# A change to a kernel

A Trainium2 kernel in raw Bass. Each change is traced through the code before it is run; then its result is given, and at the end why.

## The inputs

From the reference program:

~~~python
D_MODEL = 1024
BATCH = 1
SEQ = 2048
DEPTH = 1
CHUNK = 64
WINDOW = 128
WINDOW_CHUNKS = WINDOW // CHUNK
N_Q_HEADS = 8
N_KV_HEADS = 2
Q_PER_KV = N_Q_HEADS // N_KV_HEADS
HEAD_DIM = 64
ATTN_WIDTH = N_Q_HEADS * HEAD_DIM
KV_WIDTH = N_KV_HEADS * HEAD_DIM
SSM_WIDTH = D_MODEL // 2
SSM_GROUP = 16
SSM_GROUPS = SSM_WIDTH // SSM_GROUP
SSM_STATE = 64
DT_MIN = 1e-3
DT_MAX = 1e-1
N_BRANCHES = 2
IN_WIDTH = ATTN_WIDTH + 2 * KV_WIDTH + SSM_WIDTH + N_BRANCHES * D_MODEL
D_FF = 2816
CONV_WIDTH = 3
REL_BUCKETS = 32
REL_MAX_DIST = 128
RMS_EPS = 1e-6
NEG_INF = -1e30
kernel_name = "hybrid_swa_sink_s5_convffn_block"
~~~

The reference program's inputs, by name, type and shape:

~~~text
x: float32 [1, 2048, 1024]
w_in: float32 [1, 1024, 3328]
attn_sinks: float32 [1, 8]
w_attn_branch: float32 [1, 512, 1024]
lam_re: float32 [1, 32, 64]
lam_im: float32 [1, 32, 64]
log_dt: float32 [1, 32]
ssm_b_re: float32 [1, 32, 64, 16]
ssm_b_im: float32 [1, 32, 64, 16]
ssm_c_re: float32 [1, 32, 16, 64]
ssm_c_im: float32 [1, 32, 16, 64]
ssm_d: float32 [1, 512]
w_glu: float32 [1, 512, 512]
b_glu: float32 [1, 512]
w_ssm_branch: float32 [1, 512, 1024]
w_out: float32 [1, 1024, 1024]
rel_bias: float32 [32, 8]
norm_mix: float32 [1, 1024]
norm_ffn: float32 [1, 1024]
w_up: float32 [1, 1024, 5632]
conv_w: float32 [1, 3, 5632]
conv_b: float32 [1, 5632]
w_down: float32 [1, 2816, 1024]
norm_final: float32 [1024]
~~~

## The kernel

This version passes the check below. Parts that the changes do not touch are left out, as marked.

~~~python
from contextlib import ExitStack
import numpy as np
import concourse.bass as bass
from concourse import mybir
F32 = mybir.dt.float32
F32R = mybir.dt.float32r
I32 = mybir.dt.int32
BF16 = mybir.dt.bfloat16
ALU = mybir.AluOpType
ACT = mybir.ActivationFunctionType
AX = mybir.AxisListType
P = 128
SEQ, D = 2048, 1024
T = 1024
BLOCKS = SEQ // T
HALF = 512
TT = T // P
KD = D // P
HD, QH = 64, 8
CH = 64
SW, SG, SC, SS = 512, 32, 16, 64
STEP = 8
PAIRS = SG // 2
# ... lines 24 to 27 left out
NREL = 3 * CH - 1
EPS = 1e-6
MASKED = -1e30
N_IN, N_GATE, N_GLU, N_AB, N_OUT = 10, 2 * KD, 2, KD, KD
# ... lines 32 to 38 left out
U_TABLES = 12
# ... lines 40 to 46 left out
TB_W, TB_C, TB_T, TB_V, TB_N = 0, 256, 512, 768, 1280
# ... lines 48 to 56 left out
def shape_constants():
    rel = np.arange(NREL) - (2 * CH - 1)
    onehot = (rel_bucket(rel)[None, :] == np.arange(32)[:, None]).astype(np.float32)
    eye = np.eye(P, dtype=np.float32)
    return onehot, eye
def build(nc, A):
    with ExitStack() as ctx:
        base_t = ctx.enter_context(nc.sbuf_tensor("arena", [P, ARENA // 4], F32))
        base = nc.sbuf_base - ARENA
        assert base >= 0 and base_t is not None
        def at(name, kib, shape, dt=F32):
            return nc.alloc_sbuf_tensor_at(name, [P] + shape, dt, offset=base + int(kib * K))
        def sem(name):
            return ctx.enter_context(nc.semaphore(name))
        def wait(eng, s, v):
            if not isinstance(v, int) or v > 0:
                eng.wait_ge(s, v)
        act_hi = at("act_hi", 0, [KD, T], F32R)
        act_lo = at("act_lo", 32, [KD, T], F32R)
        attn_hi = at("attn_hi", 64, [4, T], F32R)
        attn_lo = at("attn_lo", 80, [4, T], F32R)
        xres = at("xres", 64, [TT, D])
        xin = at("xin", 96, [TT, D])
        uT = at("uT", 96, [4, T])
        logit = [at(f"logit{i}", 112 + 4 * i, [8, P]) for i in range(2)]
        probT = [at(f"probT{i}", 120 + 4 * i, [8, P]) for i in range(2)]
        ytok = at("ytok", 112, [STEP, SW])
        ybr_hi = at("ybr_hi", 96, [4, T], F32R)
        ybr_lo = at("ybr_lo", 112, [4, T], F32R)
        qT = at("qT", 128, [T // CH, 4, CH])
        kT = at("kT", 144, [CH + T])
        v_odd = at("v_odd", 148.5, [TT, P])
        v_even = at("v_even", 152.5, [TT + 1, P])
        vT = at("vT", 112, [T])
        ustep = at("ustep", 128, [SG, STEP, SC])
        s5s = [144, 152, 96]
        ssT = [at(f"ssT{i}", s5s[i], [2, P]) for i in range(3)]
        s_rot = [at(f"s_rot{i}", s5s[i] + 1, [2, P]) for i in range(3)]
        s_tmp = [at(f"s_tmp{i}", s5s[i] + 2, [2, P]) for i in range(3)]
        s_scan = [at(f"s_scan{i}", s5s[i] + 3, [2, P]) for i in range(3)]
# ... lines 97 to 102 left out
        yT_hi = at("yT_hi", 144, [4, T], F32R)
        yT_lo = at("yT_lo", 160, [4, T], F32R)
        glu_s = [at(f"glu_s{i}", 128 + 2 * i, [HALF]) for i in range(2)]
        glu_y = [at(f"glu_y{i}", 132 + 2 * i, [HALF]) for i in range(2)]
        sig = [at(f"sig{i}", a, [T]) for i, a in enumerate((136, 140, 128, 132))]
# ... lines 108 to 122 left out
        pre = [at(f"pre{i}", 80 + 4.5 * i, [T + 2]) for i in range(2)]
        zc = [[at(f"z{n}{i}", 64 + 8 * n + 4 * i, [T]) for i in range(2)] for n in range(2)]
# ... lines 125 to 133 left out
        def keep(name, shape, dt=F32):
# ... lines 135 to 137 left out
            assert kept[0] * K <= ARENA
            return t
        ident = keep("ident", [P])
        kprev = keep("kprev", [CH])
        vprev = keep("vprev", [P])
        halo = keep("halo", [FT, 2, 2])
        convp = keep("convp", [FT, 2, 4])
# ... lines 145 to 148 left out
        gain = keep("gain", [KD])
        bglu = keep("bglu", [4])
        sink = keep("sink", [2, 2, 2])
        stat_x, stat_f, stat_o = ({n: keep(f"{n}_{which}", [TT]) for n in ("ssq", "var", "std", "rstd", "nt1", "nt2")}
# ... lines 153 to 162 left out
        ps = ctx.enter_context(nc.psum_tensor("ps", [P, 8, HALF], F32))
        raw_in = [sem(f"raw_loaded{i}") for i in range(2)]
        raw_free = [sem(f"raw_free{i}") for i in range(2)]
        hi_made = sem("w_hi_made")
# ... lines 167 to 172 stand in the diff
        set_evac = sem("setup_evacuated")
        s5_in = sem("s5_inputs_loaded")
        set_zero = sem("tables_zeroed")
        bias_st = sem("bias_table_stored")
# ... lines 177 to 185 left out
        sq_x, sq_f, sq_o = sem("x_squares_summed"), sem("ffn_squares_summed"), sem("out_squares_summed")
        var_x, var_f, var_o = sem("x_variance_ready"), sem("ffn_variance_ready"), sem("out_variance_ready")
        std_x, std_f, std_o = sem("x_std_ready"), sem("ffn_std_ready"), sem("out_std_ready")
# ... lines 189 to 192 left out
        proj_done = sem("projection_first_half_done")
        proj_evac = sem("projection_half_out")
# ... lines 195 to 264 left out
        chain_v = sem("dve_order")
# ... lines 266 to 298 left out
        def out_parts(blk):
            return 1 + sum(len(tail_parts(b)) for b in range(blk)) + blk
        FFN_PARTS = [(0, 4), (4, 6), (6, 7), (7, 8)]
# ... lines 302 to 313 left out
        def x_half(blk, h):
            return xnext[:, :, :] if blk and h == 0 else xin[:, 4 * h:4 * h + 4, :]
        class Order:
# ... lines 317 to 321 left out
            def settle(self, eng):
                eng.wait_ge(self.sem, self.n if self.reg is None else self.reg * self.per + self.n)
            def link(self, eng, ins):
                self.mark(ins)
                self.settle(eng)
            def enter(self, reg, per):
                self.reg, self.per, self.start = reg, per, self.n
            def leave(self, iters):
                assert self.n - self.start == self.per, (self.n - self.start, self.per)
# ... lines 331 to 338 left out
        def bc(ap, shape):
            return ap.to_broadcast(shape)
        def place(first, *named):
            out = []
            for name, shape in named:
                out.append(at("set_" + name, first, shape))
                first += (int(np.prod(shape)) * 4 + 31) // 32 * 32 / K
            return out
        per, vec, powers = [PAIRS], [PAIRS, SC], [PAIRS, STEP + 1]
        tcs, = place(64, ("tcs", [PAIRS, 2, NCH]))
        wt, = place(64, ("wt", [PAIRS, 2, P]))
        t_a, t_b = place(80, ("t_a", [PAIRS * STEP * SC]), ("t_b", [PAIRS * STEP * SC]))
        kmat, = place(80, ("kmat", [PAIRS, 2, P]))
        wsr, wsi = place(96, ("wsr", [PAIRS, STEP, SC]), ("wsi", [PAIRS, STEP, SC]))
        cpr, bbr, bbi = place(116, ("cpr", [PAIRS, STEP + 1, SC]), ("bbr", vec), ("bbi", vec))
        bre, bim, cre, cim = place(148.5, ("bre", vec), ("bim", vec), ("cre", vec), ("cim", vec))
        pwr, pwi, rvr, rvi, lamr, lami, ldt = place(
            152.5, ("pwr", powers), ("pwi", powers), ("rvr", [PAIRS, STEP]), ("rvi", [PAIRS, STEP]),
            ("lamr", per), ("lami", per), ("ldt", per))
        short = ("dt", "lrdt", "mag", "th", "k", "r", "half", "sh", "abr", "abi", "nr", "den", "rden", "cfr", "cfi", "e")
        sm = dict(zip(short, place(155, *((n, per) for n in short))))
        e2 = at("set_e2", 156, per, I32)
        long_ = ("sn", "cs", "t1", "t2", "q1r", "q1i", "q2r", "q2i")
        sm.update(zip(long_, place(157, *((n, per) for n in long_))))
        dskip, = place(157.5, ("dskip", [SG, SC]))
        cpi, = place(160, ("cpi", [PAIRS, STEP + 1, SC]))
# ... lines 365 to 377 stand in the diff
        def _(sp):
            def load(n, b, unit):
                wait(sp, raw_free[b], n)
                src = A["wu"][bass.ds(unit, 1)].rearrange("u p n -> (u p) n")
                sp.dma_start(w_raw[b][:, :], src).then_inc(raw_in[b], 16)
            def store_state_output():
                sp.wait_ge(set_dve, 5)
                for g in range(2):
                    rows = slice(SS * g, SS * g + SS)
                    for ri, cp in enumerate((cpr, cpi)):
                        lo = TB_V + ri * 256 + g * P
                        sp.dma_start(A["tables"][:, rows, lo:lo + P].rearrange("g p n -> p g n"),
                                      cp[rows, :, 1:, :].rearrange("p a t c -> p a (t c)")).then_inc(v_st, 16)
            def store_first_order():
                sp.wait_ge(set_dve, 6)
                sp.wait_ge(set_zero, 16 * 5)
                for g in range(2):
                    for s in range(STEP):
                        lo = TB_T + g * P + s * SC
                        sp.dma_start(A["tables"][:, s * SC:(s + 1) * SC, lo:TB_T + g * P + P].rearrange("g p n -> p g n"),
                                      kmat[0:SC, :, g, 0:P - s * SC]).then_inc(set_out, 16)
            def load_pair(i, c):
                for n in range(2):
                    src = A["wu"][bass.ds(i * 4 + (U_UP + 2 * c + n), 1)].rearrange("u p n -> (u p) n")
                    sp.dma_start(pair_raw[c % 2][n][:, :, :].rearrange("p k n -> p (k n)"), src).then_inc(pair_in[c % 2], 16)
            def store_ff(blk, i, c):
                sp.wait_ge(ff_done, i * 2 + (blk * FT + c + 1))
                dst = A["ff"][bass.ds(i * 2 + c, 1)].rearrange("u p t -> (u p) t")
                sp.dma_start(dst, zc[0][c % 2][:, :]).then_inc(ff_st[c % 2], 16)
            def load_down(blk, i, c, k0):
                sp.wait_ge(raw_free[c % 2], i * 2 + (blk * (UNITS // 2) + U_FFN // 2 + c // 2))
                src = A["wu"][bass.ds(i * 4 + (U_DN + c - k0), 1)].rearrange("u p n -> (u p) n")
                sp.dma_start(w_raw[c % 2][:, :], src).then_inc(raw_in[c % 2], 16)
            def load_ff(blk, i, c, p):
                if not isinstance(i, int) or c >= 4:
                    sp.wait_ge(ff_ready, i * 4 + (blk * ITEMS + c - 3))
                src = A["ff"][bass.ds(i * 4 + (c - p * FT), 1)].rearrange("u p t -> (u p) t")[:, p * HALF:(p + 1) * HALF]
                sp.dma_start(ff_raw[c % 4], src).then_inc(ffr_in[c % 4], 16)
            def ffn_traffic(blk):
                x2 = A["x2"].rearrange("(n p) d -> p n d", p=P)
# ... lines 418 to 449 left out
                for k in range(4, 8):
# ... lines 451 to 454 left out
                    if k == 7:
# ... lines 456 to 460 left out
                        if blk + 1 < BLOCKS:
                            load_x(sp, blk + 1)
# ... lines 463 to 469 left out
                with sp.Fori(6, 11) as i:
                    for c in range(4):
                        load_down(blk, i, c, FT)
# ... lines 473 to 483 stand in the diff
                    for g in range(2):
                        rows = slice(SS * g, SS * g + SS)
                        for ri in range(2):
# ... lines 487 to 493 stand in the diff
                    store_first_order()
                first = U_TABLES // 2 + 1 if blk == 0 else 0
                with sp.Fori(first, U_FFN // 2) as i:
                    for b in range(2):
                        load(i + blk * (UNITS // 2), b, i * 2 + b)
                ffn_traffic(blk)
            sp.wait_ge(set_zero, 16 * 5)
            sp.wait_ge(bias_st, 16)
# ... lines 502 to 505 left out
        def _(pool):
# ... lines 507 to 510 left out
            def split(n_slot, n_all, b, hi, lo):
                pool.wait_ge(raw_in[b], n_slot * 16 + 16)
                pool.sem_inc(apart, 1)
                nc.gpsimd.tensor_copy(hi, w_raw[b][:, :]).then_inc(hi_made, 1)
                pool.wait_ge(hi_made, n_all + 1)
                nc.gpsimd.tensor_tensor(lo, w_raw[b][:, :], f(hi), ALU.subtract).then_inc(w_ready, 1)
# ... lines 517 to 522 left out
            for blk in range(BLOCKS):
# ... lines 524 to 539 left out
                def half(j, i, c):
# ... lines 541 to 559 left out
                half(W12, 0, 1)
                def period(i, c):
                    here = isinstance(i, int)
                    if not here or c:
                        half(W22, i, c)
                    if not here or c + 1 < FT:
                        half(S1, i, c + 1)
                        half(S2, i, c + 1)
                    if not here or c + 2 < FT:
                        half(W11, i, c + 2)
                        half(W12, i, c + 2)
                    if not here or c + 1 < FT:
                        half(S3, i, c + 1)
                        half(S4, i, c + 1)
# ... lines 574 to 594 left out
        def _(act):
            order = Order(chain_a)
            def copy(out, in_, s=None, n=1, **kw):
                ins = nc.scalar.activation(out, in_, kw.pop("func", ACT.Identity), **kw)
# ... lines 599 to 623 stand in the diff
                act.wait_ge(set_zero, 16 * 5)
                for hp in range(2):
                    src = heads[hp][:, CH - 1:CH - 1 + CH * (NREL - 1)].rearrange("g (q r) -> q g r", q=CH)
                    rows = slice(CH * hp, CH * hp + CH)
                    act.dma_start(bias[rows, 2, :, :], src[:, :, 0:2 * CH]).then_inc(bias_in, 16)
                    act.dma_start(bias[rows, 1, :, 0:CH], src[:, :, CH:2 * CH]).then_inc(bias_in, 16)
                    act.dma_start(bias[rows, 1, :, CH:], src[:, :, 0:CH]).then_inc(bias_in, 16)
                    if blk == 0:
                        act.dma_start(bias[rows, 0, :, 0:CH], src[:, :, CH:2 * CH]).then_inc(bias_in, 16)
            def store_phases():
                act.wait_ge(set_dve, 3)
                act.dma_start(A["tables"][:, :, TB_C:TB_T].rearrange("g p n -> p g n"),
                              tcs[:, :, :, :].rearrange("p a b n -> p a (b n)")).then_inc(set_out, 16)
            def state_input():
                act.wait_ge(set_out, 16)
                for j in range(8):
                    act.wait_ge(set_pe, 1 + j + 1)
                    copy(wt[:, 2 * j:2 * j + 2].rearrange("p a b n -> p (a b n)"), ps[:, 2 + j % 4, :], set_evac, 1)
                act.wait_ge(set_evac, 9)
                act.dma_start(A["tables"][:, :, TB_W:TB_C].rearrange("g p n -> p g n"),
                              wt[:, :, :, :].rearrange("p a b n -> p a (b n)")).then_inc(set_out, 16)
            def first_order():
                for j in range(4):
                    act.wait_ge(set_pe, 9 + j + 1)
                    for g in range(2):
                        copy(kmat[0:SC, 4 * j:4 * j + 4, g, :], ps[0:SC, 4 + 2 * (j % 2) + g, :].rearrange("p (a n) -> p a n", a=4),
                             set_evac if g else None)
            def square(src, stat, i, sq, count):
                wait(act, sq, count - 1)
                nc.scalar.activation(junk[i % 2][:, :].bitcast(BF16), src, ACT.Square,
                                     accum_out=stat["ssq"][:, i:i + 1]).then_inc(sq, 1)
            def root(stat, var, std, count, lo, hi):
                act.wait_ge(var, count)
                copy(stat["std"][:, lo:hi], stat["var"][:, lo:hi], std, 1, func=ACT.Sqrt)
            def transposed_hi(blk, h):
                for n in range(8 * h, 8 * h + 8):
# ... lines 660 to 669 stand in the diff
                act.wait_ge(dn_evac, blk * TT + i + 1)
                square(xres[:, i, :], stat_o, i, sq_o, blk * TT + i)
            def store_out(blk, i):
                act.wait_ge(o_ready, blk * TT + i + 1)
# ... lines 674 to 687 stand in the diff
                    dst = (qT[:, 8 * h:8 * h + 8, u, :] if u < 4 else kT[:, CH + h * HALF:CH + (h + 1) * HALF] if u == 4
                           else vT[:, cols] if u == 5 else uT[:, u - 6, cols])
                    act.wait_ge(*((s_used, blk * U_OUT + proj_unit(n) + 1) if h else (proj_done, blk * N_IN + u + 1)))
                    src = ps[:, h, :].rearrange("p (a q) -> p a q", q=CH) if u < 4 else ps[:, h, :]
                    copy(dst, src, proj_evac, 1)
# ... lines 693 to 704 stand in the diff
                        load_bias(blk)
                        if blk == 0:
                            store_phases()
                gates = A["gates"]
# ... lines 709 to 711 left out
                def gate_out(n):
# ... lines 713 to 715 left out
                    copy(stage[h][:, :], ps[:, h, :], gate_evac, 1)
# ... lines 717 to 723 left out
                def sigmoid(t):
                    act.wait_ge(sig_in[t % 4], 16 * (blk * 4 + t // 4 + 1))
                    copy(sig[t % 4][:, :], sig[t % 4][:, :], sig_ready, 1, func=ACT.Sigmoid)
# ... lines 727 to 735 stand in the diff
                    act.wait_ge(vtr_done, blk * 2 + j + 1)
                    src = ps[:, 6 + j, :].rearrange("p (t n) -> p t n", t=4)
                    copy(v_odd[:, 4 * j:4 * j + 4, :], src)
                    copy(v_even[0:CH, 4 * j:4 * j + 4, :], src[0:CH])
                    order.mark(copy(v_even[CH:, 4 * j + 1:4 * j + 5, :], src[CH:]))
                order.settle(act)
                copy(kprev[:, :], kT[:, T:T + CH])
                copy(vprev[CH:, :], v_even[CH:, TT, :], kv_ready, 1)
                for n in range(15 if blk == 0 else 12, 20):
                    proj_out(n)
                if blk == 0:
                    first_order()
                def attn_out_hi(i):
# ... lines 749 to 754 left out
                    copy(attn_hi[:, :, i * P:(i + 1) * P].rearrange("p j (a q) -> p j a q", a=2), src, ah_done, 1)
                def load_rec(n):
                    act.dma_start(tbl_r[n % NR][:, :], A["tables"][n][:, 0:N_REC]).then_inc(rec_in[n % NR], 16)
                def load_outp(n):
                    act.dma_start(tbl_o[n % NO][:, :], A["tables"][n][:, TB_T:]).then_inc(outp_in[n % NO], 16)
                def steps_out(lo, hi):
                    for s in range(lo, hi):
                        act.wait_ge(utr_done, blk * STEP + s + 1)
                        copy(ustep[:, :, s, :], ps[:, 4 + s % 2, :].rearrange("p (g c) -> p g c", g=SG), ustep_ready, 1)
                for i in range(TT + 2):
                    if 1 <= i <= TT:
# ... lines 766 to 771 left out
                        copy(esk[b][:, :], dif[b][:, :], exp_done, 1, func=ACT.Exp)
# ... lines 773 to 853 left out
                act.dma_start(gffn[:, :], bc(A["norm_ffn"], [P, D])).then_inc(gffn_in, 16)
                def ffn_root(p):
                    lo, hi = FFN_PARTS[p]
# ... lines 857 to 962 left out
                act.dma_start(gfin[:, :], bc(A["norm_final"], [P, D])).then_inc(gfin_in, 16)
                with act.Fori(1, 4) as i:
                    for c in range(4):
                        down_hi(i, c)
# ... lines 967 to 973 stand in the diff
                down_hi(0, 23)
                out_square(blk, 3)
                down_hi(0, 24)
                down_hi(0, 25)
                root(stat_o, var_o, std_o, out_parts(blk), 0, 4)
# ... lines 979 to 985 left out
                if blk + 1 == BLOCKS:
                    for i in range(4, TT):
                        out_square(blk, i)
                        root(stat_o, var_o, std_o, out_parts(blk) + i - 3, i, i + 1)
# ... lines 990 to 993 left out
        def _(dve):
            v = nc.vector
            order = Order(chain_v)
            def link(ins):
                order.link(dve, ins)
# ... lines 999 to 1005 stand in the diff
                x = sm["t2"][:, :]
                link(ts(k, x, 1.4426950408889634, MAGIC, ALU.mult, ALU.add))
# ... lines 1008 to 1016 left out
            def norm_scale(stat, lo, hi, sq, sq_count, var, std, part):
                c = slice(lo, hi)
# ... lines 1019 to 1029 left out
            def transposed_lo(blk, h):
                for n in range(8 * h, 8 * h + 8):
                    k = n % 8
                    cols = slice(h * HALF, (h + 1) * HALF)
                    dve.wait_ge(hi_done, blk * 24 + n + 1)
                    stt(act_lo[:, k, cols], ps[:, 4 + n % 4, :], gain[:, k:k + 1], f(act_hi[:, k, cols]),
                        ALU.mult, ALU.subtract).then_inc(act_ready, 1)
            def out_root(blk, lo, hi, part):
                norm_scale(stat_o, lo, hi, sq_o, blk * TT + hi, var_o, std_o, part)
                if lo == 0:
                    dve.wait_ge(gfin_in, 16 * (blk + 1))
            def out_scaled(i):
                stt(xres[:, i, :], xres[:, i, :], stat_o["rstd"][:, i:i + 1], gfin[:, :], ALU.mult, ALU.mult).then_inc(o_ready, 1)
            def out_norm(blk, lo, hi, part):
                out_root(blk, lo, hi, part)
                for i in range(lo, hi):
                    out_scaled(i)
            def norm_x(blk, h):
                norm_scale(stat_x, 4 * h, 4 * h + 4, sq_x, blk * TT + 4 * h + 4, var_x, std_x, 2 * blk + h + 1)
                for i in range(4 * h, 4 * h + 4):
# ... lines 1050 to 1056 stand in the diff
            link(ts(s["k"], s["th"], 1.0 / (2 * np.pi), MAGIC, ALU.mult, ALU.add))
            link(ts(s["k"], s["k"], -MAGIC, None, ALU.add))
            c1 = 6.28125
            c2 = float(np.float32(np.round((2 * np.pi - c1) * 2 ** 20) / 2 ** 20))
            c3 = float(2 * np.pi - c1 - c2)
            link(stt(s["r"], s["k"], -c1, s["th"], ALU.mult, ALU.add))
            link(stt(s["r"], s["k"], -c2, s["r"], ALU.mult, ALU.add))
            link(stt(s["r"], s["k"], -c3, s["r"], ALU.mult, ALU.add))
# ... lines 1065 to 1071 stand in the diff
            link(tt(s["abr"], s["mag"], s["cs"], ALU.mult))
            link(tt(s["abi"], s["mag"], s["sn"], ALU.mult))
            link(ts(s["nr"], s["abr"], -1.0, None, ALU.add))
            link(tt(s["t1"], lamr[:, :], lamr[:, :], ALU.mult))
            link(tt(s["t2"], lami[:, :], lami[:, :], ALU.mult))
# ... lines 1077 to 1085 left out
                    link(stt(outi, t1, -1.0, t2, ALU.mult, ALU.subtract))
                else:
                    link(tt(outi, t1, t2, ALU.subtract if conj else ALU.add))
# ... lines 1089 to 1097 stand in the diff
            src = (s["cs"], s["sn"])
            for j in range(3):
                dst = (s["q1r"], s["q1i"]) if j % 2 == 0 else (s["q2r"], s["q2i"])
# ... lines 1101 to 1106 left out
            while n < NCH:
# ... lines 1108 to 1110 left out
                cmul(tcs[:, :, 0, n:2 * n], tcs[:, :, 1, n:2 * n], tcs[:, :, 0, 0:n], tcs[:, :, 1, 0:n],
                     bc(tcs[:, :, 0, n - 1:n], wn), bc(tcs[:, :, 1, n - 1:n], wn), ta, tb)
                n *= 2
            dve.sem_inc(set_dve, 1)
            w3 = [P, PAIRS, SC]
            ta3 = t_a[:, 0:PAIRS * SC].rearrange("p (a c) -> p a c", a=PAIRS)
            tb3 = t_b[:, 0:PAIRS * SC].rearrange("p (a c) -> p a c", a=PAIRS)
            cmul(bbr[:, :, :], bbi[:, :, :], bc(sm["cfr"][:, :].unsqueeze(2), w3), bc(sm["cfi"][:, :].unsqueeze(2), w3),
                 bre[:, :, :], bim[:, :, :], ta3, tb3)
            link(v.memset(pwr[:, :, 0], 1.0))
            link(v.memset(pwi[:, :, 0], 0.0))
            for t in range(1, STEP + 1):
                cmul(pwr[:, :, t], pwi[:, :, t], pwr[:, :, t - 1], pwi[:, :, t - 1], s["abr"], s["abi"], s["t1"], s["t2"])
            for t in range(STEP):
                link(v.tensor_copy(rvr[:, :, t], pwr[:, :, STEP - 1 - t]))
                link(v.tensor_copy(rvi[:, :, t], pwi[:, :, STEP - 1 - t]))
            def outer(outr, outi, pr, pi, xr, xi, n, negate):
                w4 = [P, PAIRS, n, SC]
                ta = t_a[:, 0:PAIRS * n * SC].rearrange("p (a t c) -> p a t c", a=PAIRS, t=n)
                tb = t_b[:, 0:PAIRS * n * SC].rearrange("p (a t c) -> p a t c", a=PAIRS, t=n)
                pr4, pi4 = (bc(q.unsqueeze(3), w4) for q in (pr, pi))
                xr4, xi4 = (bc(q.unsqueeze(2), w4) for q in (xr, xi))
                cmul(outr, outi, pr4, pi4, xr4, xi4, ta, tb, negate=negate)
            outer(wsr[:, :, :, :], wsi[:, :, :, :], rvr[:, :, :], rvi[:, :, :], bbr[:, :, :], bbi[:, :, :], STEP, False)
            dve.sem_inc(set_dve, 1)
            link(v.tensor_copy(cpr[:, :, 0, :], cre[:, :, :]))
            link(ts(cpi[:, :, 0, :], cim[:, :, :], -1.0, None, ALU.mult))
            outer(cpr[:, :, 1:, :], cpi[:, :, 1:, :], pwr[:, :, 1:], pwi[:, :, 1:], cre[:, :, :], cim[:, :, :], STEP, True)
            dve.sem_inc(set_dve, 1)
            dg = dskip[0:SC, :, :]
            link(tt(dg, dg, bc(ident[0:SC, 0:SC].unsqueeze(1), [SC, SG, SC]), ALU.mult))
            dve.wait_ge(set_evac, 13)
            km = kmat[0:SC, :, :, 0:SC].rearrange("p a g c -> p (a g) c")
            v.tensor_tensor(km, km, dg, ALU.add).then_inc(set_dve, 1)
            for blk in range(BLOCKS):
# ... lines 1146 to 1234 left out
                for n in range(8):
# ... lines 1236 to 1238 left out
                    tt(yT_lo[:, kt, :].rearrange("p (n t) -> p t n", t=STEP)[sel], ps[:, 2 + n % 6, :].rearrange("p (t n) -> p t n", t=4),
                       f(yT_hi[:, kt, :]).rearrange("p (n t) -> p t n", t=STEP)[sel], ALU.subtract).then_inc(y_ready, 1)
# ... lines 1241 to 1307 left out
                def ffn_scaled(p):
                    lo, hi = FFN_PARTS[p]
# ... lines 1310 to 1312 left out
                    if hi < TT:
                        dve.wait_ge(x2_st, 16 * (blk * TT + hi))
# ... lines 1315 to 1354 left out
                def conv_row(i, c):
                    v.tensor_copy(conv_v[c % 2][:, :], convp[:, bass.ds(i * 2 + c, 1)].rearrange("p a u c -> p (a u c)")).then_inc(row_v, 1)
                def near(n, i, c):
# ... lines 1358 to 1360 left out
                    stt(z, pre[n][:, 1:T + 1], conv_v[c % 2][:, 4 * n + 1:4 * n + 2], z, ALU.mult, ALU.add).then_inc(near_done, 1)
                def far(n, i, c):
                    dve.wait_ge(near_done, conv_no(n, blk, i, c))
                    z = zc[n][c % 2][:, :]
                    stt(z, pre[n][:, 0:T], conv_v[c % 2][:, 4 * n:4 * n + 1], z, ALU.mult, ALU.add).then_inc(far_done, 1)
# ... lines 1366 to 1480 left out
                for k in range(16, 23):
                    down_low(0, k)
                    if blk + 1 < BLOCKS and k in (16, 18):
                        norm_x(blk + 1, k // 2 - 8)
# ... lines 1485 to 1490 left out
                out_root(blk, 0, 4, out_parts(blk))
# ... lines 1492 to 1500 left out
                for i in range(4, TT):
                    down_add(i)
                    if blk + 1 == BLOCKS and i > 4:
                        out_norm(blk, i - 1, i, out_parts(blk) + i - 4)
                if blk + 1 == BLOCKS:
                    out_norm(blk, TT - 1, TT, out_parts(blk) + 4)
# ... lines 1507 to 1514 stand in the diff
                for j in range(8):
                    if j >= 4:
                        pe.wait_ge(set_evac, 1 + j - 3)
                    for q in range(4):
                        w = (wsr, wsi)[q % 2][:, 2 * j + q // 2].rearrange("p t c -> p (t c)")
                        ins = nc.tensor.transpose(ps[:, 2 + j % 4, q * P:(q + 1) * P], w, ident[:, :])
                    ins.then_inc(set_pe, 1)
                pe.wait_ge(set_evac, 9)
            def s5_first_order():
                pe.wait_ge(set_dve, 5)
                pe.wait_ge(kv_ready, 1)
                for j in range(4):
                    if j >= 2:
                        pe.wait_ge(set_evac, 9 + j - 1)
                    for g in range(2):
                        rows = slice(SS * g, SS * g + SS)
                        for q in range(4):
                            p = 4 * j + q
                            o = ps[0:SC, 4 + 2 * (j % 2) + g, q * P:(q + 1) * P]
                            mm(o, bbr[rows, p, :], cpr[rows, p, 0:STEP, :].rearrange("p t c -> p (t c)"), start=True, stop=False)
                            ins = mm(o, bbi[rows, p, :], cpi[rows, p, 0:STEP, :].rearrange("p t c -> p (t c)"), start=False, stop=True)
                    ins.then_inc(set_pe, 1)
                pe.wait_ge(set_evac, 13)
            def transposes(blk, h):
                for n in range(8 * h, 8 * h + 8):
# ... lines 1540 to 1546 left out
                    for q in range(4):
                        src = x_half(blk, h)[:, q, k * P:(k + 1) * P]
                        ins = nc.tensor.transpose(ps[:, 4 + n % 4, q * P:(q + 1) * P], src, ident[:, :])
                    ins.then_inc(tr_done, 1)
            def operands(blk, lo, hi):
                for m in range(lo, hi):
# ... lines 1553 to 1561 left out
                    for q in range(4):
# ... lines 1563 to 1567 left out
                        ins = nc.tensor.transpose(ps[:, operand_bank(m), q * P:(q + 1) * P], src, ident[:, :])
                    ins.then_inc(ftr_done, 1)
            def unit_half(bank, b, h, srcs_hi, srcs_lo, k0=0, kn=KD):
                cols = slice(h * HALF, (h + 1) * HALF)
                for k in range(kn):
                    ins = three(ps[:, bank, :], w_hi[b][:, k0 + k, :], w_lo[b][:, k0 + k, :], srcs_hi[:, k, cols], srcs_lo[:, k, cols],
                                k == 0, k == kn - 1)
# ... lines 1575 to 1587 stand in the diff
                    ins.then_inc(s_used if h else proj_done, 1)
                def gate(n):
                    u, h = n // 2, n % 2
                    if h == 0:
                        pe.wait_ge(w_ready, w0 + gate_unit(u) + 1)
                    if n < 2:
                        pe.wait_ge(proj_evac, blk * 2 * N_IN + 11 + n)
                    elif n < 4:
                        pe.wait_ge(proj_evac, (blk + 1) * 2 * N_IN - 3 + n)
                    else:
# ... lines 1598 to 1606 stand in the diff
                pe.wait_ge(proj_evac, blk * 2 * N_IN + 12)
                for j in range(2):
                    for q in range(4):
                        i = 4 * j + q
                        ins = nc.tensor.transpose(ps[:, 6 + j, q * P:(q + 1) * P], vT[:, i * P:(i + 1) * P], ident[:, :])
                    ins.then_inc(vtr_done, 1)
                def qk(i):
                    if i >= 1:
                        pe.wait_ge(logits_read, blk * TT + i)
                    now, before = CH + i * P, i * P
                    for pr in range(2):
                        for par in range(2):
                            for g in range(2):
                                rows = slice(CH * g, CH * g + CH)
                                lhs = qT[rows, 2 * i + par, 2 * pr:2 * pr + 2, :].rearrange("p a q -> p (a q)")
                                c = par * 256 + pr * P
                                if par:
                                    ins = mm(ps[:, 4 + g, c:c + P], lhs, kT[rows, now:now + P], start=True, stop=True)
                                else:
                                    mm(ps[:, 4 + g, c:c + CH], lhs, kT[rows, now:now + CH], start=True, stop=True)
                                    ins = mm(ps[:, 4 + g, c + CH:c + P], lhs, kT[rows, before:before + CH], start=True, stop=True)
                    ins.then_inc(qk_done, 1)
                def p_transposes(i):
# ... lines 1630 to 1632 left out
                    for j in range(8):
                        ins = nc.tensor.transpose(ps[:, 6 + j // 4, (j % 4) * P:(j % 4 + 1) * P], logit[i % 2][:, j, :], ident[:, :])
                    ins.then_inc(tp_done, 1)
                def pv(i):
# ... lines 1637 to 1639 left out
                    for par in range(2):
                        for g in range(2):
                            vv = (v_even, v_odd)[par][:, i, CH * g:CH * g + CH]
                            rhs = probT[i % 2][:, 4 * g + 2 * par:4 * g + 2 * par + 2, :].rearrange("p a n -> p (a n)")
                            ins = mm(ps[CH * g:CH * g + CH, 2 + i % 2, par * 256:(par + 1) * 256], vv, rhs, start=True, stop=True)
# ... lines 1645 to 1654 stand in the diff
                for i in range(TT + 2):
                    if i < TT:
                        qk(i)
# ... lines 1658 to 1662 left out
                    if i == TT:
                        pe.wait_ge(proj_evac, (blk + 1) * 2 * N_IN)
                        pe.wait_ge(logits_read, (blk + 1) * TT)
                    if i >= TT:
                        for s in range((i - TT) * 4, (i - TT) * 4 + 4):
                            if s >= 2:
                                pe.wait_ge(ustep_ready, blk * STEP + s - 1)
                            for q in range(4):
                                src = uT[:, q, :].rearrange("p (n t) -> p t n", t=STEP)[:, s, :]
                                ins = nc.tensor.transpose(ps[:, 4 + s % 2, q * P:(q + 1) * P], src, ident[:, :])
                            ins.then_inc(utr_done, 1)
                pe.wait_ge(ustep_ready, (blk + 1) * STEP)
                pe.wait_ge(attn_ready, (blk + 1) * TT)
                for n in range(PAIRS + 3):
                    if n < PAIRS:
                        if n >= 2:
                            pe.wait_ge(st_ready, blk * PAIRS + n - 1)
                        for g in range(2):
                            src = ustep[:, 2 * n + g].rearrange("p t c -> p (t c)")
                            ins = nc.tensor.transpose(ps[:, 2 + n % 2, g * P:(g + 1) * P], src, ident[:, :])
                        ins.then_inc(st_done, 1)
                    if 1 <= n <= PAIRS:
# ... lines 1685 to 1690 left out
                        for ri in range(2):
                            for g in range(2):
                                ins = mm(ps[SS * g:SS * g + SS, s_bank[m % 2], ri * P:(ri + 1) * P],
# ... lines 1694 to 1843 left out
                def down_bank(c, bank, first, last):
                    q, half = bank // 2, bank % 2
                    tok, cols = slice(q * P, (q + 1) * P), slice(half * HALF, (half + 1) * HALF)
                    hi, lo = wd[c % 4]
# ... lines 1848 to 1897 left out
INPUTS = ["x", "wu", "rel_bias", "sinks", "lam_re", "lam_im", "log_dt", "b_re", "b_im", "c_re", "c_im", "ssm_d",
          "norm_mix", "norm_ffn", "norm_final", "b_glu", "conv", "onehot", "eye"]
def lay_out(x, w_in, attn_sinks, w_attn_branch, lam_re, lam_im, log_dt, ssm_b_re, ssm_b_im, ssm_c_re, ssm_c_im,
# ... lines 1901 to 1926 left out
    conv = np.concatenate([np.asarray(conv_w)[0], np.asarray(conv_b)], axis=0)
    conv = conv.reshape(4, 2, FT, P).transpose(3, 2, 1, 0)
    sinks = np.repeat(np.asarray(attn_sinks)[0].reshape(4, 2).transpose(1, 0), HD, axis=0)
    onehot, eye = shape_constants()
# ... lines 1931 to 1942 left out
def program(nc, arrays):
    A = {n: nc.dram_tensor(f"in_{n}", list(arrays[n].shape), F32, kind="ExternalInput").ap() for n in INPUTS}
    A["out"] = nc.dram_tensor("out_0", [SEQ, D], F32, kind="ExternalOutput").ap()
    A["tables"] = nc.dram_tensor("tables", [PAIRS, P, TB_N], F32, kind="Internal").ap()
    A["gates"] = nc.dram_tensor("gates", [N_GATE, P, T], F32, kind="Internal").ap()
    A["ff"] = nc.dram_tensor("ff", [FT, P, T], F32, kind="Internal").ap()
    A["x2"] = nc.dram_tensor("x2", [T, D], F32, kind="Internal").ap()
    A["bias_scr"] = nc.dram_tensor("bias_scr", [QH, CH, NREL], F32, kind="Internal").ap()
# ... lines 1951 to 1959 left out
~~~

## The check

Each version is built for the chip and then run in the instruction-level simulator with its race detector on. The run must end, and the outputs must be finite and agree with the reference within bounds. A version can fail by a data race, a semaphore race, a deadlock, NaN or inf, wrong values, a read of memory that it has not written, or a refusal by the build. The simulator fills memory that was never written with NaN and refuses most reads of bytes that still belong to an earlier tile.

## Change 1, to the kernel above

~~~diff
--- before.py
+++ after.py
@@ -167,6 +167,7 @@
         w_ready = sem("w_ready")
         s_used = sem("s_units_used")
         set_in = sem("setup_loaded")
+        ident_in = sem("identity_and_gain_loaded")
         set_dve = sem("setup_dve")
         set_act = sem("setup_act")
         set_pe = sem("setup_pe")
@@ -365,13 +366,21 @@
         onehot, relb = place(169, ("onehot", [NREL]), ("relb", [QH]))
         natb, = place(170, ("natb", [NREL]))
         zeros, = place(172, ("zeros", [256]))
-        N_SET_IN = 11
+        N_SET_IN = 9
         N_S5_IN = 7
         N_SET_OUT = 1 + 2 * STEP + 1
         block = ctx.enter_context(nc.Block())
         xs = A["x"].rearrange("(n p) d -> p n d", p=P)
-        def load_x(eng, blk):
-            for j in range(4):
+        s5_loads = [(lamr[:, :], A["lam_re"]), (lami[:, :], A["lam_im"]), (ldt[:, :], A["log_dt"]),
+                    (bre[:, :, :], A["b_re"]), (bim[:, :, :], A["b_im"]), (cre[:, :, :], A["c_re"]), (cim[:, :, :], A["c_im"])]
+        loads = [(onehot[0:32, :], A["onehot"]), (relb[0:32, :], A["rel_bias"]),
+                 (dskip[0:SC, :, :], A["ssm_d"]),
+                 (bglu[:, :], A["b_glu"]), (convp[:, :, :, :], A["conv"]), (sink[:, 0, 0, :], A["sinks"][:, 0:2]),
+                 (sink[:, 0, 1, :], A["sinks"][:, 0:2]), (sink[:, 1, 0, :], A["sinks"][:, 2:4]),
+                 (sink[:, 1, 1, :], A["sinks"][:, 2:4])]
+        assert len(s5_loads) == N_S5_IN and len(loads) == N_SET_IN
+        def load_x(eng, blk, lo=0, hi=4):
+            for j in range(lo, hi):
                 eng.dma_start(x_half(blk, j // 2)[:, 2 * (j % 2):2 * (j % 2) + 2, :],
                               xs[:, blk * TT + 2 * j:blk * TT + 2 * j + 2, :]).then_inc(x_in[j], 16)
         @block.sync
@@ -473,11 +482,14 @@
                         load_ff(blk, i, c, 1)
             for blk in range(BLOCKS):
                 if blk == 0:
-                    sp.wait_ge(s5_in, 16 * N_S5_IN)
-                    sp.wait_ge(set_in, 16 * N_SET_IN)
-                    load_x(sp, 0)
+                    load_x(sp, 0, 0, 2)
                     load(0, 0, 0)
+                    load_x(sp, 0, 2, 4)
                     load(0, 1, 1)
+                    for o, i in loads:
+                        sp.dma_start(o, i).then_inc(set_in, 16)
+                    load(1, 0, 2)
+                    load(1, 1, 3)
                     sp.wait_ge(set_dve, 1)
                     sp.dma_start(A["tables"][:, :, TB_T:TB_V].rearrange("g p n -> p g n"),
                                  bc(zeros[:, :].unsqueeze(1), [P, PAIRS, 256])).then_inc(set_zero, 16)
@@ -487,7 +499,7 @@
                             lo = TB_V + ri * 256 + (1 - g) * P
                             sp.dma_start(A["tables"][:, rows, lo:lo + P].rearrange("g p n -> p g n"),
                                          bc(zeros[rows, 0:P].unsqueeze(1), [SS, PAIRS, P])).then_inc(set_zero, 16)
-                    for n in range(2, U_TABLES + 2):
+                    for n in range(4, U_TABLES + 2):
                         load(n // 2, n % 2, n)
                         if n == U_TABLES - 1:
                             store_state_output()
@@ -599,25 +611,18 @@
                 if s is not None:
                     ins.then_inc(s, n)
                 return ins
-            s5_loads = [(lamr[:, :], A["lam_re"]), (lami[:, :], A["lam_im"]), (ldt[:, :], A["log_dt"]),
-                        (bre[:, :, :], A["b_re"]), (bim[:, :, :], A["b_im"]), (cre[:, :, :], A["c_re"]), (cim[:, :, :], A["c_im"])]
-            loads = [(ident[:, :], A["eye"]), (onehot[0:32, :], A["onehot"]), (relb[0:32, :], A["rel_bias"]),
-                     (dskip[0:SC, :, :], A["ssm_d"]), (gain[:, :], A["norm_mix"]),
-                     (bglu[:, :], A["b_glu"]), (convp[:, :, :, :], A["conv"]), (sink[:, 0, 0, :], A["sinks"][:, 0:2]),
-                     (sink[:, 0, 1, :], A["sinks"][:, 0:2]), (sink[:, 1, 0, :], A["sinks"][:, 2:4]),
-                     (sink[:, 1, 1, :], A["sinks"][:, 2:4])]
+            act.dma_start(ident[:, :], A["eye"]).then_inc(ident_in, 16)
+            act.dma_start(gain[:, :], A["norm_mix"]).then_inc(ident_in, 16)
             for o, i in s5_loads:
                 act.dma_start(o, i).then_inc(s5_in, 16)
-            for o, i in loads:
-                act.dma_start(o, i).then_inc(set_in, 16)
-            assert len(s5_loads) == N_S5_IN and len(loads) == N_SET_IN
-            act.wait_ge(set_pe, 1)
-            copy(natb[0:QH, :], ps[0:QH, 3, 0:NREL], set_evac, 1)
-            act.wait_ge(set_evac, 1)
-            act.dma_start(A["bias_scr"], bc(natb[0:QH, :].unsqueeze(1), [QH, CH, NREL])).then_inc(bias_st, 16)
-            act.wait_ge(set_dve, 2)
-            copy(sm["sn"][:, :], sm["r"][:, :], func=ACT.Sin)
-            copy(sm["sh"][:, :], sm["half"][:, :], set_act, 1, func=ACT.Sin)
+            def bias_and_angles():
+                act.wait_ge(set_pe, 1)
+                copy(natb[0:QH, :], ps[0:QH, 3, 0:NREL], set_evac, 1)
+                act.wait_ge(set_evac, 1)
+                act.dma_start(A["bias_scr"], bc(natb[0:QH, :].unsqueeze(1), [QH, CH, NREL])).then_inc(bias_st, 16)
+                act.wait_ge(set_dve, 2)
+                copy(sm["sn"][:, :], sm["r"][:, :], func=ACT.Sin)
+                copy(sm["sh"][:, :], sm["half"][:, :], set_act, 1, func=ACT.Sin)
             def load_bias(blk):
                 heads = A["bias_scr"].rearrange("(g h) q r -> h g (q r)", h=2)
                 act.wait_ge(bias_st, 16)
@@ -660,10 +665,10 @@
                     k = n % 8
                     act.wait_ge(tr_done, blk * 16 + n + 1)
                     copy(act_hi[:, k, h * HALF:(h + 1) * HALF], ps[:, 4 + n % 4, :], hi_done, 1, scale=gain[:, k:k + 1])
-            def x_squares(blk, h):
-                for i in range(4 * h, 4 * h + 4):
+            def x_squares(blk, lo, hi):
+                for i in range(lo, hi):
                     act.wait_ge(x_in[i // 2], 16 * (blk + 1))
-                    square(x_half(blk, h)[:, i % 4, :], stat_x, i, sq_x, blk * TT + i)
+                    square(x_half(blk, i // 4)[:, i % 4, :], stat_x, i, sq_x, blk * TT + i)
             def x_root(blk, h):
                 root(stat_x, var_x, std_x, 2 * blk + h + 1, 4 * h, 4 * h + 4)
             def out_square(blk, i):
@@ -674,14 +679,15 @@
                 act.dma_start(A["out"].rearrange("(n p) d -> n p d", p=P)[blk * TT + i], xres[:, i, :]).then_inc(out_st, 16)
             for blk in range(BLOCKS):
                 if blk == 0:
-                    x_squares(blk, 0)
+                    x_squares(blk, 0, 4)
                     x_root(blk, 0)
-                    x_squares(blk, 1)
+                    x_squares(blk, 4, 6)
+                    act.wait_ge(ident_in, 16 * 2)
                     transposed_hi(blk, 0)
+                    x_squares(blk, 6, 8)
                     x_root(blk, 1)
                 else:
                     transposed_hi(blk, 0)
-                transposed_hi(blk, 1)
                 def proj_out(n):
                     u, h = n // 2, n % 2
                     cols = slice(h * HALF, (h + 1) * HALF)
@@ -693,12 +699,16 @@
                 if blk == 0:
                     act.wait_ge(chain_p, 3)
                 copy(kT[:, 0:CH], kprev[:, :])
-                for n in range(12):
+                for n in (0, 2, 1) + tuple(range(3, 12)):
                     proj_out(n)
-                    if blk and n == 0:
-                        for i in range(4, TT):
-                            out_square(blk - 1, i)
-                        root(stat_o, var_o, std_o, out_parts(blk - 1) + 1, 4, 8)
+                    if n == 0:
+                        transposed_hi(blk, 1)
+                        if blk:
+                            for i in range(4, TT):
+                                out_square(blk - 1, i)
+                            root(stat_o, var_o, std_o, out_parts(blk - 1) + 1, 4, 8)
+                        else:
+                            bias_and_angles()
                     if blk and 4 <= n < TT:
                         store_out(blk - 1, n)
                     if n == 7:
@@ -727,9 +737,10 @@
                 gate_out(0)
                 gate_out(1)
                 if blk == 0:
+                    proj_out(12)
+                    proj_out(13)
                     state_input()
-                    for n in range(12, 15):
-                        proj_out(n)
+                    proj_out(14)
                     act.wait_ge(set_dve, 5)
                 copy(v_even[CH:, 0, :], vprev[CH:, :])
                 for j in range(2):
@@ -967,7 +978,7 @@
                 for k in range(16, 23):
                     down_hi(0, k)
                     if blk + 1 < BLOCKS and k in (16, 18):
-                        x_squares(blk + 1, k // 2 - 8)
+                        x_squares(blk + 1, 2 * k - 32, 2 * k - 28)
                         x_root(blk + 1, k // 2 - 8)
                 for i in range(3):
                     out_square(blk, i)
@@ -999,7 +1010,6 @@
             tt, ts, stt = v.tensor_tensor, v.tensor_scalar, v.scalar_tensor_tensor
             MAGIC = 12582912.0
             v.memset(zeros[:, :], 0.0).then_inc(set_dve, 1)
-            dve.wait_ge(s5_in, 16 * N_S5_IN)
             def exp_of(out, x):
                 k, r, e = sm["k"][:, :], sm["t1"][:, :], sm["e"][:, :]
                 link(ts(sm["t2"][:, :], x, -87.0, 88.0, ALU.max, ALU.min))
@@ -1050,7 +1060,13 @@
                     x = x_half(blk, h)[:, i % 4, :]
                     ts(x, x, stat_x["rstd"][:, i:i + 1], None, ALU.mult).then_inc(xn_ready, 1)
             s = {n: t[:, :] for n, t in sm.items()}
+            norm_x(0, 0)
+            dve.wait_ge(ident_in, 16 * 2)
+            transposed_lo(0, 0)
+            norm_x(0, 1)
+            dve.wait_ge(s5_in, 16 * N_S5_IN)
             exp_of(s["dt"], ldt[:, :])
+            transposed_lo(0, 1)
             link(tt(s["lrdt"], lamr[:, :], s["dt"], ALU.mult))
             exp_of(s["mag"], s["lrdt"])
             link(tt(s["th"], lami[:, :], s["dt"], ALU.mult))
@@ -1065,7 +1081,6 @@
             link(ts(s["r"], s["r"], -3.1415925, 3.1415925, ALU.max, ALU.min))
             v.tensor_scalar(s["half"], s["r"], 0.5, None, ALU.mult).then_inc(set_dve, 1)
             dve.wait_ge(set_in, 16 * N_SET_IN)
-            norm_x(0, 0)
             dve.wait_ge(set_act, 1)
             link(tt(s["cs"], s["sh"], s["sh"], ALU.mult))
             link(ts(s["cs"], s["cs"], -2.0, 1.0, ALU.mult, ALU.add))
@@ -1089,9 +1104,6 @@
             cmul(s["cfr"], s["cfi"], lamr[:, :], lami[:, :], s["nr"], s["abi"], s["t1"], s["t2"], conj=True)
             link(tt(s["cfr"], s["cfr"], s["rden"], ALU.mult))
             link(tt(s["cfi"], s["cfi"], s["rden"], ALU.mult))
-            transposed_lo(0, 0)
-            norm_x(0, 1)
-            transposed_lo(0, 1)
             link(tt(s["t1"], s["mag"], s["mag"], ALU.mult))
             link(tt(s["t1"], s["t1"], s["t1"], ALU.mult))
             link(tt(rho[:, :], s["t1"], s["t1"], ALU.mult))
@@ -1507,8 +1519,6 @@
         @block.tensor
         def _(pe):
             mm = nc.tensor.matmul
-            pe.wait_ge(set_in, 16 * N_SET_IN)
-            mm(ps[0:QH, 3, 0:NREL], relb[0:32, :], onehot[0:32, :], start=True, stop=True).then_inc(set_pe, 1)
             def s5_state_input():
                 pe.wait_ge(set_dve, 4)
                 pe.wait_ge(set_evac, 1)
@@ -1575,13 +1585,15 @@
                 return ins
             for blk in range(BLOCKS):
                 w0 = blk * UNITS
+                if blk == 0:
+                    pe.wait_ge(ident_in, 16 * 2)
                 transposes(blk, 0)
                 def proj(n):
                     u, h = n // 2, n % 2
                     if h == 0:
                         pe.wait_ge(w_ready, w0 + proj_unit(n) + 1)
                     if n >= 2:
-                        pe.wait_ge(proj_evac, blk * 2 * N_IN + n - 1)
+                        pe.wait_ge(proj_evac, blk * 2 * N_IN + (3 if n == 3 else n - 1))
                     if n in (12, 13):
                         pe.wait_ge(gate_evac, blk * GATES + n - 11)
                     ins = unit_half(h, proj_unit(n) % 2, h, act_hi, act_lo)
@@ -1598,9 +1610,12 @@
                         pe.wait_ge(gate_evac, blk * GATES + n - 1)
                     ins = unit_half(h, gate_unit(u) % 2, h, act_hi, act_lo)
                     ins.then_inc(s_used if h else gate_done, 1)
-                for n in range(12):
+                for n in (0, 2, 1) + tuple(range(3, 12)):
                     if n == 1:
                         transposes(blk, 1)
+                        if blk == 0:
+                            pe.wait_ge(set_in, 16 * N_SET_IN)
+                            mm(ps[0:QH, 3, 0:NREL], relb[0:32, :], onehot[0:32, :], start=True, stop=True).then_inc(set_pe, 1)
                     if n < 2:
                         pe.wait_ge(act_ready, blk * 24 + 8 * n + 8)
                     proj(n)
@@ -1645,10 +1660,10 @@
                     ins.then_inc(pv_done, 1)
                 gate(0)
                 gate(1)
-                if blk == 0:
-                    s5_state_input()
                 for n in range(12, 20):
                     proj(n)
+                    if blk == 0 and n == 13:
+                        s5_state_input()
                 if blk == 0:
                     s5_first_order()
                 pe.wait_ge(kv_ready, blk + 1)
~~~

### Trace

1. Hunks, in order.
- New semaphore `ident_in`.
- `N_SET_IN` 11→9. The load lists move to the common part, and `load_x` takes a range.
- SP: x pieces, weight units 0 to 3 and the nine small loads are reordered. Its waits on `s5_in` and `set_in` go. The table loop starts at unit 4.
- ACT: loads `ident` and `gain` itself. `bias_and_angles` is now called later.
- ACT: `x_squares` takes lo/hi. In block 0 it is split 0-4, 4-6, 6-8.
- ACT: `proj_out` order becomes 0, 2, 1, 3..11, with `transposed_hi(blk, 1)` after n = 0.
- ACT: `proj_out(12)` and `proj_out(13)` move ahead of `state_input()`.
- ACT: block 1 square arguments are rewritten.
- DVE: both `norm_x` and both `transposed_lo` calls move to the start of setup.
- PE: the bias matmul moves to n = 1. The projection order changes, and so does the wait of proj(3). `s5_state_input()` now follows proj(13).

2. Counts. `loads` prints onehot, relb, dskip, bglu, convp and four sinks, which is 9 = `N_SET_IN`. `s5_loads` has 7. `ident` and `gain` give 32 on `ident_in`, and every wait asks for 16 * 2, the full total. The SP order load_x(0,2), load(0,0,0), load_x(2,4), load(0,1,1), load(1,0,2), load(1,1,3), then n = 4.. keeps slot n % 2 and count n // 2. Load (1,0,2) waits for raw_free[0] ≥ 1, which Pool can give after splitting unit 0. The x1 squares at k = 16 and 18 become 2k-32..2k-28 = 0..4 and 4..8, the same tiles as before.

3. Who covers the first reads of `ident` and `gain`? PE waits on `ident_in` before `transposes(0, 0)`, ACT before `transposed_hi(0, 0)`, DVE before `transposed_lo(0, 0)`. The onehot/relb matmul has its own `set_in` wait, and DVE still waits on `set_in` before dskip. Each reader has its wait.

4. Projection order. proj(0) writes bank 0. proj(2) writes bank 0 after `proj_evac` ≥ 1, which is the evacuation of 0. proj(1) writes bank 1 for the first time in the block. ACT evacuates in the order 0, 2, 1, 3. proj(3) waits for 3, so output 1 is out of bank 1. proj(4) waits for 3, so output 2 is out of bank 0. proj(5) waits for 4, so output 3 is out. On the ACT side n = 2 waits proj_done ≥ 2, n = 1 waits s_used ≥ 1 and n = 3 waits s_used ≥ 2, all increasing in issue order. The banks hold.

5. Is there a cycle at the start? DVE norm_x(0,0) needs squares 0..3 and the root, which ACT issues first. PE transposes half 0, ACT writes hi and DVE writes lo. DVE norm_x(0,1) needs squares 6 and 7, which ACT issues after `transposed_hi(0, 0)`. DVE then runs exp_of and reaches `transposed_lo(0, 1)`, which needs hi_done 9..16. ACT makes these after proj_out(0), and that needs proj(0) with act_ready 8. PE next does proj(2) after one evacuation, then transposes half 1, then the bias matmul. ACT waits set_pe ≥ 1, then set_dve ≥ 2 (zeros, half), and after `transposed_lo(0, 1)` DVE reaches half without ACT. Then set_act releases DVE. No cycle appears. The full waits inside `transposes` are left out.

6. Does the later setup overwrite x while PE still reads it? `xin` is at 96..128 KiB, `wsr` at 96, `bbr` at 125. DVE passes `transposed_lo(0, 1)` with hi_done 16 before writing these, and hi_done 16 follows tr_done 16. Ordered.

7. Where do early projection outputs land? `qT` covers 128..144 KiB, `kT` 144..148.25, `vT` 112..116. The s5 inputs start at 148.5 and `cpr` at 116, so n = 0..11 misses them.

8. Now `proj_out(12)` and `proj_out(13)`. u = 12 // 2 = 6, so dst is `uT[:, u - 6, cols]` = `uT[:, 0, 0:512]`. `uT = at("uT", 96, [4, T])` puts that at 96..98 KiB, and n = 13 at 98..100 KiB. `wsr, wsi = place(96, ...)`: `wsr` has 16 * 8 * 16 * 4 = 8192 bytes, at 96..104 KiB, and `wsi` is at 104..112. Both go through `at` with the same base, on all 128 partitions. So the two outputs overwrite the first half of `wsr`, pairs 0..7.

9. Is `wsr` dead by then? Its readers are the transposes in `s5_state_input`: `w = (wsr, wsi)[q % 2][:, 2 * j + q // 2]`, j = 0..7. Pairs 0..7 are read at j = 0..3. PE now runs that function after proj(13). ACT runs proj_out(12) and proj_out(13) before `state_input()`. In the removed order the transposes came before proj(12), and ACT evacuated all eight groups before touching `uT`. Nothing replaces that order.

10. Does any wait order the write and the read? Before `uT` is written, ACT waits for proj_done ≥ 7 (n = 12) and s_used for n = 13. Those say proj(12) and proj(13) are done, while the transposes come later on PE. PE in `s5_state_input` waits on `set_dve` ≥ 4 and `set_evac` ≥ 1; for j ≥ 4 on `set_evac`. The evacuation of 13 is not waited for before the first transposes: proj(13) itself only asks for proj_evac ≥ 12. So the ACT write of 98..100 KiB and PE's j = 2, 3 reads are unordered.

11. The writer side is open too. DVE fills `wsr` between set_dve 3 and 4 in `outer(wsr...)`. ACT's latest printed DVE wait before proj_out(12) is `act.wait_ge(set_dve, 3)` in `store_phases`. ACT's write to 96 KiB therefore runs with nothing ordering it against DVE's writes of `wsr`. The overview page of the Trainium skill says the engines are independent processors and that unsynchronised access to the same memory is a real hazard. If ACT lands last, the tables are spoiled; if DVE lands last, u is spoiled. The values are wrong in either case.

12. PSUM on that path: banks 0 and 1 for proj, 2..5 for the state transposes. ACT reaches `state_input()` after proj_out(13), while from ACT PE needs only proj_evac 12 and gate_evac 2 to finish proj(13). No deadlock stops the run before the overlap.

13. Weighing. The waits, the counts and the projection reorder hold. The move of outputs 12 and 13 ahead of the state tables' last read puts `uT` on live `wsr` bytes, with no semaphore between ACT and DVE or between ACT and PE. Wrong values would follow, but the race detector should meet the unordered SBUF accesses first. Forecast: a data race in block 0 on 96..100 KiB.

Verdict before the run: it fails with a data race (chance of passing: 3 in 100).

### Result

The version failed with a data race.

~~~text
RaceCondition: Single-core race (core 0)
WRITE(uT_55) without proper synchronization with prior op WRITE(set_wsr_231) which is DVE instruction #243, but this WRITE is only synchronized with DVE instructions through #168.
Prior Instruction I-4811 : DVE TensorTensor wait:S[dve_order]>=216 out=[dt.float32@set_wsr_231_set:[[2048, 128], [1, 2048]]] in=[dt.float32@set_t_a_228_set:[[2048, 128], [1, 2048]], dt.float32@set_t_b_229_set:[[2048, 128], [1, 2048]]] op=AluOpType.subtract  update:S[dve_order]++1
Current Instruction I-2032 : ACT Activation wait:S[projection_first_half_done]>=7 out=[dt.float32@uT_55_set:[[4096, 128], [1, 512]]] in=[dt.float32@ps_set:[[4096, 128], [1, 512]], 0, 1, 0] func=ActivationFunctionType.Identity  update:S[projection_half_out]++1
~~~

## Trying a fix

Steps 8 to 11 found it: the message's `uT_55` write, gated by `projection_first_half_done` >= 7, is `proj_out(12)`; `set_wsr_231` is DVE #243, while ACT is ordered only through #168. Putting `state_input()` first supplies both missing orders, against table writes and PE's reads.

~~~diff
--- before.py
+++ after.py
@@ -738,8 +738,7 @@
                 gate_out(1)
                 if blk == 0:
-                    proj_out(12)
-                    proj_out(13)
                     state_input()
-                    proj_out(14)
+                    for n in range(12, 15):
+                        proj_out(n)
                     act.wait_ge(set_dve, 5)
                 copy(v_even[CH:, 0, :], vprev[CH:, :])
~~~

The eight `set_pe` waits follow PE's `set_dve` >= 4 and every table transpose, so `uT` is written after both. PE may keep proj(12) and proj(13) first: they need `proj_evac` 11 and 12 and `gate_evac` 1 and 2, all given before `state_input()`. Their results wait in banks 0 and 1 while the transposes use 2 to 5; proj(14) needs evacuation 13, which comes later without a cycle. A fault in left-out waits remains the main risk. Chance of passing: 84 in 100.

The patched version passed the check.

The run confirms that restoring ACT's order cures the fault; the patched version was not run on a chip. It gives up one part of the change, the evacuation of outputs 12 and 13 ahead of `state_input()`. PE still issues proj(12) and proj(13) before the table transposes. The pass covers the change's other reorderings only together, so no single hunk is proven by it.

## Why change 1 failed

The rule: a write to reused bytes must be ordered after the earlier writes of those bytes and after every read of their old contents, whichever engines make them. It comes from the message and from the overview page of the Trainium skill: engines are independent processors. Before the change, the `set_pe` waits in `state_input()` gave ACT both orders. A chip could be harmed too (not run): where DVE writes last, the u values there are lost, and where ACT writes last but before PE's reads, the table factors there are lost.

The trace in hindsight. The forecast was right. Step 8 decided it by placing `uT[:, 0]` on `wsr`, and step 11 found the very pair reported. One sentence goes too far: step 11's "wrong in either case" leaves out the timing in which ACT writes after PE has read `wsr`, where the values would survive by luck. Step 10 is also narrower than the code: `proj_evac` ≥ 12 covers outputs 0 to 11 only, so the evacuation of 12, at 96 to 98 KiB, is just as unordered against PE's reads at j = 0 and 1. The ACT against PE pair of steps 9 and 10 is not in the message; it follows from the printed waits, and the patched version orders it too. Step 2's `raw_free` hand-over and step 4's `s_used` values rest on left-out lines, as does step 5's reading of `transposes`. The patched version, which keeps these reorderings, settles them for the simulator only.

To carry over. When a write is moved earlier in an arena with fixed addresses, work out its destination bytes, check them against every buffer there that may still be written or read, and find what orders each pair.
